# A change to a kernel

A Trainium2 kernel in Tile for eight cores. Each change is traced through the code before it is run; then its result is given, and at the end why.

## The inputs

From the reference program:

~~~python
D_MODEL = 1024
BATCH = 1
SEQ = 256
DEPTH = 2
GRID_W = 64
NA_HEADS = 4
NA_HEAD_DIM = 64
NA_KH = 8
NA_KW = 16
NA_QB = 16
MLA_HEADS = 4
MLA_Q_LORA = 256
MLA_KV_LORA = 128
MLA_NOPE = 64
MLA_ROPE = 32
MLA_V = 64
GQA_HEADS = 8
GQA_KV_HEADS = 2
GQA_HEAD_DIM = 64
N_BRANCHES = 3
FFN_HIDDEN = -(-8 * D_MODEL // (3 * 256)) * 256
Q_BLOCK = 128
ROPE_THETA = 10000.0
AXIAL_THETA = 10000.0
NORM_EPS = 1e-6
N_MOD = 6
kernel_name = "hybrid_na_mla_gqa_encoder"
_drawn_inputs = setup_float32
def setup_float32(seed: int = 0) -> dict:
    key = jax.random.key(0)
    ks = jax.random.split(key, 24)
    f32 = jnp.float32
    def w(k, shape, fan_in):
        return jax.random.normal(k, shape, f32) * fan_in ** -0.5
    def gain(k, shape):
        return 1.0 + 0.02 * jax.random.normal(k, shape, f32)
    L, D = DEPTH, D_MODEL
    return {
        "x": jax.random.normal(ks[0], (BATCH, SEQ, D), f32),
        "c": jax.random.normal(ks[1], (BATCH, D), f32),
        "ada_w": w(ks[2], (L, D, N_MOD * D), D),
        "ada_b": 0.02 * jax.random.normal(ks[3], (L, N_MOD * D), f32),
        "norm_mix_g": gain(ks[4], (L, D)),
        "norm_ffn_g": gain(ks[5], (L, D)),
        "w_in": w(ks[6], (L, D, _in_cols()), D),
        "na_rpb": 0.1 * jax.random.normal(ks[7], (L, NA_HEADS, 2 * NA_KH - 1, 2 * NA_KW - 1), f32),
        "mla_q_norm_g": gain(ks[8], (L, MLA_Q_LORA)),
        "mla_kv_norm_g": gain(ks[9], (L, MLA_KV_LORA)),
        "mla_w_uq": w(ks[10], (L, MLA_Q_LORA, MLA_HEADS * (MLA_NOPE + MLA_ROPE)), MLA_Q_LORA),
        "mla_w_ukv": w(ks[11], (L, MLA_KV_LORA, MLA_HEADS * (MLA_NOPE + MLA_V)), MLA_KV_LORA),
        "gqa_q_norm_g": gain(ks[12], (L, GQA_HEAD_DIM)),
        "gqa_k_norm_g": gain(ks[13], (L, GQA_HEAD_DIM)),
        "w_br_na": w(ks[14], (L, NA_HEADS * NA_HEAD_DIM, D), NA_HEADS * NA_HEAD_DIM),
        "w_br_mla": w(ks[15], (L, MLA_HEADS * MLA_V, D), MLA_HEADS * MLA_V),
        "w_br_gqa": w(ks[16], (L, GQA_HEADS * GQA_HEAD_DIM, D), GQA_HEADS * GQA_HEAD_DIM),
        "w_out": w(ks[17], (L, D, D), D),
        "ffn_w_gate_up": w(ks[18], (L, D, 2 * FFN_HIDDEN), D),
        "ffn_w_down": w(ks[19], (L, FFN_HIDDEN, D), FFN_HIDDEN),
        "final_norm_g": gain(ks[20], (D,)),
    }
def setup_float32(seed=0):
    import zlib
    import numpy as np
    out = dict(_drawn_inputs(seed))
    spreads = {}
    factors = {'norm_mix_g': 6.47,
     'norm_ffn_g': 3.02,
     'na_rpb': 4.574,
     'mla_q_norm_g': 8.0,
     'mla_kv_norm_g': 8.0,
     'gqa_q_norm_g': 8.0,
     'gqa_k_norm_g': 8.0,
     'final_norm_g': 2.969}
    for name, (base, spread) in spreads.items():
        noise = np.random.default_rng([zlib.crc32(name.encode()), seed]).standard_normal(out[name].shape)
        drawn = base * np.exp(spread * noise) if base else spread * noise
        out[name] = __import__('jax').numpy.asarray(drawn.astype(out[name].dtype))
    for name, factor in factors.items():
        out[name] = (out[name] * factor).astype(out[name].dtype)
    return out
def setup_inputs():
    return {k: jnp.asarray(v).astype(jnp.bfloat16) for k, v in setup_float32(0).items()}
~~~

## The kernel

This version passes the check below. Parts that the changes do not touch are left out, as marked.

~~~python
import numpy as np
import ml_dtypes
from concourse import mybir
import concourse.bass as bass
BF = mybir.dt.bfloat16
F16 = mybir.dt.float16
F32 = mybir.dt.float32
ACT = mybir.ActivationFunctionType
ALU = mybir.AluOpType
AX = mybir.AxisListType
ALL8 = ("core_a", "core_b", "hbm")
L, S, D = 2, 256, 1024
FH = 352
EPS = 1e-6
C_QN, C_QG, C_CQ, C_CKV, C_KR, C_KG, C_KN, C_VG, C_VN = 0, 64, 192, 448, 576, 608, 672, 736, 800
WCOLS = 864
XS = 1.0 / 16
def input_shard_spec():
    return {
        "c": (None, ALL8),
        "ada_w": (None, ALL8, None),
        "w_br_na": (None, None, ALL8),
        "w_br_mla": (None, None, ALL8),
        "w_br_gqa": (None, None, ALL8),
        "w_out": (None, None, ALL8),
        "ffn_w_down": (None, None, ALL8),
    }
def _tables():
# ... lines 29 to 33 left out
    def group(pos):
        ang = (pos[:, None].astype(np.float32) * inv[None, :].astype(np.float32)).astype(np.float64)
        c, s = np.cos(ang), np.sin(ang)
        return np.concatenate([c, c], 1), np.concatenate([-s, s], 1)
    ct, st = group(pos_t)
# ... lines 39 to 42 left out
    for half in range(2):
        for tab, kr, gq in ((cos[0], ct, cg), (cos[1], st, sg)):
            for ch in range(2):
                tab[half, :, ch * 96:ch * 96 + 32] = kr[ch * 128:(ch + 1) * 128]
# ... lines 47 to 52 left out
    for half in range(2):
        tr[half, 0:32] = ct[half * 128:(half + 1) * 128].T
        tr[half, 32:64] = st[half * 128:(half + 1) * 128].T
    c = np.arange(64)
    ws = np.clip(c - 8, 0, 48)
    valid = (c[None, :] >= ws[:, None]) & (c[None, :] < ws[:, None] + 16)
    vflip = valid[::-1]
    m = np.tile(vflip, (2, 4)).astype(np.float32)
# ... lines 61 to 69 left out
def kernel(tc, ins, outs):
    nc = tc.nc
    ins = {k: v if isinstance(v, bass.AP) else v[:] for k, v in ins.items()}
    pe, dve, act, pool_e, sp = nc.tensor, nc.vector, nc.scalar, nc.gpsimd, nc.sync
    nat_np, tr_np, mask_np, ij_np = _tables()
# ... lines 75 to 79 left out
    with contextlib.ExitStack() as es:
        cp = es.enter_context(tc.sbuf_pool(name="cp", bufs=1))
        wk = es.enter_context(tc.sbuf_pool(name="wk", bufs=1))
        pp = es.enter_context(tc.psum_pool(name="pp", bufs=1))
        ET = mybir.EngineType
        es.enter_context(tc.manual_schedule(engines={ET.Activation, ET.PE, ET.DVE, ET.Pool, ET.SP}))
        def bank(i, shape, dt=F32, name="bk"):
            return pp.tile(shape, dt, name=name, tag=f"b{i}")
        def dma(out, in_, eng=None):
            in_ = in_ if isinstance(in_, bass.AP) else in_[:]
            (eng or sp).dma_start(out=out, in_=in_)
        def tables(name):
            act.preload_act_table_set(name)
        SILU, LNEXP = "silu_and_others", "natural_log_exp_and_others"
        xn = cp.tile([128, 2, D], BF, name="xn")
# ... lines 95 to 97 left out
        HC = (118, 117, 117)
# ... lines 99 to 103 left out
        ccol = cp.tile([128, 1], BF, name="ccol")
        dma(ccol[:], ins["c"].rearrange("o d -> d o"))
        ij = cp.tile([128, 2, 128], BF, name="ij")
        dma(ij[:], ij_d[:])
        adap = []
        def load_ada(l, q):
            adap.append(cp.tile([128, 2048], BF, name=f"ada{l}{q}", tag="adap", bufs=5))
            n = 1024 if l + q == 0 else 512
            for o in range(0, 2048, n):
                dma(adap[-1][:, o:o + n], ins["ada_w"][l][:, 2048 * q + o:2048 * q + o + n])
        load_ada(0, 0)
        vec = cp.tile([128, 2, 128], BF, name="vec")
# ... lines 116 to 132 left out
        gr = cp.tile([1, 2, L, 64], BF, name="gr")
# ... lines 134 to 137 left out
        ones = cp.tile([128, 512], BF, name="ones")
        dve.memset(ones[:], 1.0)
        ones32 = cp.tile([128, 128], F32, name="ones32")
        dve.memset(ones32[:], 1.0)
        epst = cp.tile([128, 2], F32, name="epst")
        dve.memset(epst[:, 0:1], EPS)
        dve.memset(epst[:, 1:2], EPS * XS * XS)
        def warm(n):
            ps = bank(7, [128, 512])
            for _ in range(n):
                pe.matmul(ps[:], lhsT=ones[:, 0:128], rhs=ones[:], start=True, stop=True)
        warm(9)
        ppid = pe.partition_id()
# ... lines 151 to 154 left out
        def load_attn(l, qs):
            W = ins["w_in"][l].rearrange("(k p) f -> p k f", p=128)
            if wq[l] is None:
                wq[l] = cp.tile([128, 8, WCOLS], BF, name=f"wq{l}")
# ... lines 159 to 171 left out
        def load_v(l):
            W = ins["w_in"][l].rearrange("(k p) f -> p k f", p=128)
            t2 = ins["w_in"][l][:, 1696:1952].rearrange("(k p) (t f) -> p k t f", p=128, t=2)
            w = wq[l]
            for q in range(1 + l):
                ks = slice(4 * q, 4 * q + 4) if l else slice(0, 8)
                dma(w[:, ks, C_VG:C_VG + 64], t2[:, ks, 1, bass.ds(hk * 64, 64)])
                dma(w[:, ks, C_VN:C_VN + 64], W[:, ks, bass.ds(h * 64 + 512, 64)])
        def load_small(l):
            wukv[l] = cp.tile([128, 128], BF, name=f"wukv{l}")
            dma(wukv[l][:], ins["mla_w_ukv"][l][:, bass.ds(h * 128, 128)])
            wuq[l] = cp.tile([128, 2, 96], BF, name=f"wuq{l}")
            dma(wuq[l][:], ins["mla_w_uq"][l].rearrange("(k p) f -> p k f", p=128)[:, :, bass.ds(h * 96, 96)])
            rb[l] = cp.tile([128, 4, 64], BF, name=f"rb{l}")
            rp = ins["na_rpb"]
            for i in range(2):
                src = bass.AP(rp.tensor, l * 1860 + (5 - i) * 31 - 48,
                              [[465, 4], [62, 2], [1, 64], [31, 4], [1, 64]])
                dma(rb[l][64 * i:64 * i + 64],
                    src[bass.ds(h, 1), bass.ds(hh, 1)].rearrange("a b p r c -> (a b p) r c"))
        def load_gate(l):
            wgt[l] = cp.tile([128, 8, 3, 128], BF, name=f"wgt{l}", tag="wgt")
            W = ins["w_in"][l].rearrange("(k p) f -> p k f", p=128)
            for b in range(3):
                for q in range(2):
                    ks = slice(4 * q, 4 * q + 4)
                    dma(wgt[l][:, ks, b], W[:, ks, bass.ds(spid * 128 + (1952 + 1024 * b), 128)])
        def load_out(l):
            wbn[l] = cp.tile([128, 4, 128], BF, name=f"wbn{l}")
            dma(wbn[l][0:64], ins["w_br_na"][l].rearrange("(h p) f -> p h f", p=64))
            dma(wbn[l][64:128], ins["w_br_mla"][l].rearrange("(h p) f -> p h f", p=64))
            wbg[l] = cp.tile([128, 4, 128], BF, name=f"wbg{l}")
            wg_ = ins["w_br_gqa"][l].rearrange("(h p) f -> p h f", p=128)
            for q in range(2):
                dma(wbg[l][:, 2 * q:2 * q + 2], wg_[:, 2 * q:2 * q + 2])
            wo[l] = cp.tile([128, 8, 128], BF, name=f"wo{l}")
            w_ = ins["w_out"][l].rearrange("(k p) f -> p k f", p=128)
            for q in range(4):
                dma(wo[l][:, 2 * q:2 * q + 2], w_[:, 2 * q:2 * q + 2])
        def load_gu(l, qs):
            if wgu[l] is None:
                wgu[l] = cp.tile([128, 8, 2, FH], BF, name=f"wgu{l}", tag="wgu")
            W = ins["ffn_w_gate_up"][l].rearrange("(k p) f -> p k f", p=128)
            for gq in qs:
                g, q = gq // 4, gq % 4
                ks = slice(2 * q, 2 * q + 2)
                dma(wgu[l][:, ks, g], W[:, ks, bass.ds(spid * FH + 2816 * g, FH)])
        def load_down(l):
            wdn[l] = cp.tile([128, 8, 3, 128], BF, name=f"wdn{l}", tag="big3")
            wd = ins["ffn_w_down"][l].rearrange("(r q) f -> r q f", r=8)
            for q in range(4):
                rs_ = slice(2 * q, 2 * q + 2)
                dma(wdn[l][0:117, rs_].rearrange("p r c f -> p r (c f)"),
                    wd[rs_, 0:351].rearrange("r (n c) f -> n r (c f)", c=3))
            dma(wdn[l][117:118, :, 0], wd[:, 351:352].rearrange("r n f -> n r f"))
        load_attn(0, range(2))
        nat = cp.tile([128, 2, 320], F32, name="nat")
        for q in range(2):
            dma(nat[:, q], nat_d[bass.ds(half, 1)].rearrange("o p t c -> (o p) t c")[:, q])
        xo = cp.tile([128, 2, 128], BF, name="xo")
        dma(xo[:], ins["x"][0].rearrange("(t p) d -> p t d", p=128)[:, :, bass.ds(spid * 128, 128)])
        load_small(0)
        trt = cp.tile([128, 128], F32, name="trt")
        dma(trt[64:128, :], tr_d[bass.ds(half, 1)].rearrange("o p c -> (o p) c"))
        mask = cp.tile([128, 2, 64], BF, name="mask")
# ... lines 237 to 241 left out
        def pair(nm, shape, dt=F16):
            return [cp.tile(shape, dt, name=f"{nm}{l}") for l in range(L)]
        XW = 264
        mod0a = cp.tile([128, 8, 16], F32, name="mod0a")
        mod0b = cp.tile([128, 8, 32], F32, name="mod0b")
        mod1a = cp.tile([128, 8, 16], F32, name="mod1a")
        mod1b = cp.tile([128, 8, 32], F32, name="mod1b")
        both = lambda nm, shape: [cp.tile(shape, F16, name=nm)] * L
# ... lines 250 to 253 left out
        h1 = [cp.tile([128, 8, (XW, 256)[u]], F16, name=f"h1{u}") for u in range(2)]
        sall = [cp.tile([8, 256], F32, name=f"sall{i}") for i in range(3)]
        stok = cp.tile([128, 8, 2], F32, name="stok")
        fin = cp.tile([128, 8, 2, 128], F16, name="fin")
        shared = [mod0a, mod0b, mod1a, mod1b, oall[0], mall[0], xall[0]] + [a[0] for a in aall] + h1 + sall + [stok, fin]
        NS = 23
# ... lines 260 to 262 left out
        def gather(dst, src, pat="R p f -> S p R f"):
            s = cc.sems[next(sem_i)]
            inc = cc.remote_dma_broadcast_einops(dst, src, remote_sem=s, repeat=pat)
            cc.wait_inc(s, inc, acquire=[dst])
        def bc(ap_, shape):
            return ap_.broadcast_to(shape)
        def stt(out, in0, scalar, in1, op0, op1, eng=None, **kw):
            (eng or dve).scalar_tensor_tensor(out, in0, scalar, in1, op0, op1, **kw)
        flat = lambda a: a.rearrange("p a b -> p (a b)")
        sc = cp.tile([128, 4], F32, name="sc")
        dve.tensor_scalar(sc[:, 0:1], ccol[:], -80.0, None, ALU.max)
        act.activation(sc[:, 1:2], sc[:, 0:1], ACT.Exp, scale=-1.0)
        dve.tensor_scalar(sc[:, 2:3], sc[:, 1:2], 1.0, None, ALU.add)
        dve.reciprocal(sc[:, 2:3], sc[:, 2:3])
        dve.tensor_tensor(sc[:, 3:4], sc[:, 2:3], ccol[:], ALU.mult)
        cs = cp.tile([128, 2], BF, name="cs")
# ... lines 279 to 281 left out
        id32 = cp.tile([128, 128], F32, name="id32")
        dve.tensor_copy(id32[:], ident)
        ssx = cp.tile([128, 2], F32, name="ssx")
        junk = [wk.tile([128, D], BF, name="junk", tag=("P", "PT")[t]) for t in range(2)]
        act.activation(junk[0][:], xn[:, 0], ACT.Square, accum_out=ssx[:, 0:1])
        act.activation(junk[1][:], xn[:, 1], ACT.Square, accum_out=ssx[:, 1:2])
        xT = [bank(i, [128, 4, 256], BF) for i in range(2)]
        for j in range(8):
            for t in range(2):
                pe.transpose(xT[j // 4][:, j % 4, 128 * t:128 * t + 128], xn[:, t, 128 * j:128 * j + 128], ident)
        def mod_mm(ws, b):
            n = 16 * len(ws)
            ps = bank(b, [128, n, 2])
            for j in range(n):
                pe.matmul(ps[:, j], lhsT=ws[j // 16][:, 128 * (j % 16):128 * (j % 16) + 128], rhs=cs[:],
                          start=True, stop=True)
            return ps
        def mod_send(ps, n, dst):
            m = wk.tile([128, n], F32, name=f"mp{n}")
            dve.tensor_reduce(out=m[:], in_=ps[:], axis=AX.X, op=ALU.add)
            gather(dst[:], m[:])
        mods = pair("mods", [128, 48], F32)
        def mod_sum(src, l, o, n):
            r_ = wk.tile([128, n], F32, name=f"mr{n}")
            dve.tensor_reduce(out=r_[:], in_=src[:].rearrange("p r f -> p f r"), axis=AX.X, op=ALU.add)
            b0 = rows["ada_b"] + 48 * l + o
            dve.tensor_tensor(mods[l][:, o:o + n], r_[:], vt[:, b0:b0 + n], ALU.add)
        ps_m = mod_mm(adap[0:1], 3)
        mod_send(ps_m, 16, mod0a)
        dg32 = cp.tile([128, 2, 128], F32, name="dg32")
        for t in range(2):
            dve.tensor_scalar(dg32[:, t], id32[:], ssx[:, t:t + 1], None, ALU.mult)
        ps_s = bank(4, [128, 256])
        pe.matmul(ps_s[:], lhsT=ones32[:], rhs=flat(dg32[:]), start=True, stop=True)
        lnx = wk.tile([128, 256], F32, name="lnr")
        act.activation(lnx[:], ps_s[:], ACT.Ln, bias=epst[:, 0:1], scale=1.0 / D)
        R0 = wk.tile([128, 256], F32, name="Rf", tag="Rf")
        act.activation(R0[:], lnx[:], ACT.Exp, scale=-0.5)
        vps = bank(2, [128, 2, 128], BF)
        for i in range(2):
            pe.transpose(vps[:, i], vec[:, i], ident)
        vt = cp.tile([128, 256], F32, name="vt")
        dve.tensor_copy(vt[:], flat(vps[:]))
        id16 = cp.tile([128, 128], F16, name="id16")
        dve.tensor_copy(id16[:], ident)
        warm(8)
        grow = [None] * L
        def prep_gain(l):
            grow[l] = cp.tile([1, 2, 320], BF, name=f"grow{l}")
            g_ = grow[l]
            pool_e.memset(g_[:], 1.0)
            for q in range(2):
                for (o, n, src) in ((32, 1, 1), (128, 1, 1), (192, 2, 0)):
                    for p_ in range(2 if q else 1):
                        i_ = gr[:, src, l]
                        o_ = g_[:, q, o:o + 64 * n].rearrange("o (n c) -> o n c", n=n)
# ... lines 338 to 344 left out
        A0 = cp.tile([128, 8], F32, name="A0")
        stt(A0[:], mods[0][:, 8:16], 1.0, vt[:, rows["mix"]:rows["mix"] + 8], ALU.add, ALU.mult)
        h0 = [cp.tile([128, 8, 256], F16, name=f"h0{u}") for u in range(2)]
        hf = cp.tile([128, 8, 256], F32, name="hf", tag="big3")
        for j in range(8):
            stt(hf[:, j], xT[j // 4][:, j % 4], A0[:, j:j + 1], R0[:], ALU.mult, ALU.mult)
            act.activation(h0[0][:, j], hf[:, j], ACT.Identity, bias=mods[0][:, j:j + 1])
        for j in range(8):
            if j != 6:
                stt(h0[1][:, j], hf[:, j], mods[0][:, j:j + 1], h0[0][:, j], ALU.add, ALU.subtract)
            else:
                pool_e.tensor_scalar(hf[:, j], hf[:, j], mods[0][:, j:j + 1], None, ALU.add)
                pool_e.tensor_tensor(h0[1][:, j], hf[:, j], h0[0][:, j], ALU.subtract)
        Aown, gown = [[None, None] for _ in range(L)], [[None, None] for _ in range(L)]
        def own_cols_a():
            Aown[1][0] = cp.tile([128, 1], F32, name="Aown10")
            g0 = rows["mix"] + 8
            t_ = wk.tile([128, 8], F32, name="aown")
            stt(t_[:], mods[1][:, 8:16], 1.0, vt[:, g0:g0 + 8], ALU.add, ALU.mult)
            dve.tensor_scalar(Aown[1][0][:], t_[:, bass.ds(dpid, 1)], XS, None, ALU.mult)
        def own_cols(l, i):
            b = 24 * i
            if i == 1:
                Aown[l][i] = cp.tile([128, 1], F32, name=f"Aown{l}{i}")
                g0 = rows[("mix", "ffn")[i]] + 8 * l
                t_ = wk.tile([128, 8], F32, name="aown")
                stt(t_[:], mods[l][:, b + 8:b + 16], 1.0, vt[:, g0:g0 + 8], ALU.add, ALU.mult)
                dve.tensor_scalar(Aown[l][i][:], t_[:, bass.ds(dpid, 1)], XS, None, ALU.mult)
            gown[l][i] = cp.tile([128, 1], F32, name=f"gown{l}{i}")
            dve.tensor_scalar(gown[l][i][:], mods[l][:, b + 16:b + 24][:, bass.ds(dpid, 1)],
                              0.5 if i == 0 else 1.0, None, ALU.mult)
        btok = cp.tile([128, WCOLS], F32, name="btok")
        bb = cp.tile([128, 8, 128], F16, name="bb")
        def attn_bias_rows():
            dve.tensor_copy(bb[:], bc(mods[1][:, 0:8].unsqueeze(2), [128, 8, 128]))
            dve.tensor_scalar(h1[0][:, :, 256:257], mods[1][:, 0:8].unsqueeze(2), 0.5, None, ALU.mult)
        def ffn_bias(l):
            dve.tensor_copy(xall[l][:, :, 256:257], mods[l][:, 24:32].unsqueeze(2))
        def attn_bias_tok(a, n, b):
            ps = bank(b, [128, n])
            def mm(ks):
                for k in ks:
                    pe.matmul(ps[:], lhsT=bb[:, k], rhs=wq[1][:, k, a:a + n], start=k == 0, stop=k == 7)
            return mm, lambda: dve.tensor_copy(btok[:, a:a + n], ps[:])
        cosg, sing, wuqg, wukvg, rbm = ([None] * L for _ in range(5))
        def prep_tab(l, b):
            tabs = []
            for q in range(2):
                ps = bank(b + q, [128, 320])
                pe.matmul(ps[:], lhsT=ones[0:1, 0:128], rhs=grow[l][:, q], start=True, stop=True)
                t_ = cp.tile([128, 320], F32, name=f"tab{l}{q}")
                dve.tensor_tensor(t_[:], ps[:], nat[:, q], ALU.mult)
                tabs.append(t_)
            cosg[l], sing[l] = tabs
        def prep_w(l):
            wukvg[l] = cp.tile([128, 128], F32, name=f"wukvg{l}")
            r = rows["mkv"] + l
            pool_e.tensor_scalar(wukvg[l][:], wukv[l][:], vt[:, r:r + 1], None, ALU.mult)
            wuqg[l] = cp.tile([128, 2, 128], F32, name=f"wuqg{l}")
            sc_ = 96.0 ** -0.5
            for k in range(2):
                g = vt[:, rows["mq"] + 2 * l + k:rows["mq"] + 2 * l + k + 1]
                pool_e.tensor_scalar(wuqg[l][:, k, 0:96], wuq[l][:, k], g, sc_, ALU.mult, ALU.mult)
                for p_ in range(2):
                    pool_e.tensor_copy(wuqg[l][:, k, 96 + 16 * p_:112 + 16 * p_],
                                       wuqg[l][:, k, 80 - 16 * p_:96 - 16 * p_])
        def prep_mask(l):
            rbm[l] = cp.tile([128, 256], BF, name=f"rbm{l}")
            t_ = wk.tile([128, 256], BF, name="rbt")
            mk = lambda i: bc(mask[:, i].unsqueeze(1), [128, 4, 64])
            t3 = t_[:].rearrange("p (r c) -> p r c", r=4)
            pool_e.tensor_tensor(t3, rb[l][:], mk(0), ALU.mult)
            pool_e.tensor_tensor(rbm[l][:].rearrange("p (r c) -> p r c", r=4), t3, mk(1), ALU.add)
        def rstd_tile(sa, b):
            ps = bank(b, [128, 256])
            pe.matmul(ps[:], lhsT=ones32[0:8, :], rhs=sa[:], start=True, stop=True)
            l_ = wk.tile([128, 256], F32, name="lnr")
            act.activation(l_[:], ps[:], ACT.Ln, bias=epst[:, 1:2], scale=XS * XS / D)
            r_ = wk.tile([128, 256], F32, name="Rf", tag="Rf")
            act.activation(r_[:], l_[:], ACT.Exp, scale=-0.5)
            return r_
        def rstd_tok(sa, own, b):
            ps = bank(b, [128, 2])
            for t in range(2):
                pe.matmul(ps[:, t:t + 1], lhsT=sa[:, 128 * t:128 * t + 128], rhs=ones32[0:8, 0:1], start=True, stop=True)
            l_ = wk.tile([128, 2], F32, name="lnt")
            act.activation(l_[:], ps[:, 0:2], ACT.Ln, bias=epst[:, 1:2], scale=XS * XS / D)
            r_ = wk.tile([128, 3], F32, name="rtok")
            act.activation(r_[:, 0:2], l_[:], ACT.Exp, scale=-0.5)
            if own:
                dve.tensor_copy(r_[:, 2:3], r_[:, bass.ds(dhalf, 1)])
            return r_
        xres = cp.tile([128, 256], F32, name="xres")
        def attention(l, H, sa):
            w = wq[l]
            own = bass.ds(phalf, 128)
            chunk = [slice(0, 128), slice(128, 256)]
            pc = [bank(2, [128, 288]), bank(3, [128, 288])]
            po = bank(5, [128, 448])
            lhs = lambda u, k, i: H[u][:, k, own] if i == 2 else H[u][:, k, chunk[i]]
            out = (pc[0], pc[1], po)
            cols = (slice(448, 736), slice(448, 736), slice(0, 448))
            lo = ((0, 224), (0, 224), (64, 448))
            order = [(k, i) for k in range(8) for i in range(3)] if l == 0 else [(k, i) for i in range(3) for k in range(8)]
            for k, i in order:
                pe.matmul(out[i][:], lhsT=lhs(0, k, i), rhs=w[:, k, cols[i]], start=k == 0, stop=False)
            R = None
            if l == 0:
                prep_tab(0, 6)
                xps = bank(4, [128, 2, 128], BF)
                for t in range(2):
                    pe.transpose(xps[:, t], xo[:, t], ident)
                dve.tensor_copy(xres[:], flat(xps[:]))
                prep_w(0)
                prep_mask(0)
            def lo_mm(i, ks=range(8)):
                for k in ks:
                    a, b = lo[i]
                    pe.matmul(out[i][:, a:b], lhsT=lhs(1, k, i), rhs=w[:, k, cols[i].start + a:cols[i].start + b],
                              start=False, stop=k == 7)
# ... lines 465 to 467 left out
            lo_mm(1)
            def ev(out, in_, r, col):
                n = in_.shape[-1]
                if l > 0:
                    stt(out, in_, rt[:, r:r + 1], btok[:, col:col + n], ALU.mult, ALU.add)
                else:
                    dve.tensor_copy(out, in_)
            def evs(out, in_, r):
                if l > 0:
                    act.activation(out, in_, ACT.Copy, scale=rt[:, r:r + 1])
                else:
                    act.copy(out, in_)
            T = wk.tile([128, 320], F32, name="T", tag="T")
            ckv = wk.tile([128, 2, 128], F32, name="ckv", tag="ckv")
            K2 = wk.tile([128, 2, 128], F32, name="K2", tag="K2")
            KG = wk.tile([128, 2, 128], F32, name="KG", tag="KG")
            cq = wk.tile([128, 256], F32, name="cq", tag="cq")
            qn = wk.tile([128, 64], F32, name="qn")
            vv = wk.tile([128, 2, 128], F16, name="vv")
            st = wk.tile([128, 8], F32, name="st")
            rs = wk.tile([128, 8], F32, name="rs")
            rs2 = wk.tile([128, 4], F32, name="rs2")
            lnst = wk.tile([128, 8], F32, name="lnst")
            j1 = wk.tile([128, 256], F32, name="j1")
            j2 = wk.tile([128, 64], F32, name="j2")
            ra = wk.tile([128, 320], F32, name="ra", tag="ra")
            rbb = wk.tile([128, 320], F32, name="rbb", tag="rbb")
            v4 = lambda x, a, b: x[:, a:b].rearrange("p (g a b) -> p g a b", a=2, b=16)
            def rope_sin(a, b):
                for q in range(2):
                    pool_e.tensor_tensor(v4(rbb, a, b)[:, :, q], v4(T, a, b)[:, :, 1 - q], v4(sing[l], a, b)[:, :, q],
                                         ALU.mult)
            dve.memset(rs[:, 4:5], 1.0)
            ktmp = wk.tile([128, 2, 64], F32, name="ktmp")
            for t in range(2):
                o = 96 * t
                s2 = slice(2 * t, 2 * t + 2)
                ev(ckv[:, t], pc[t][:, 0:128], t, C_CKV)
                act.activation(j1[:, 0:128], ckv[:, t], ACT.Square, scale=128.0 ** -0.5,
                               accum_out=st[:, 2 * t + 1:2 * t + 2])
                ev(T[:, o:o + 96], pc[t][:, 128:224], t, C_KR)
                rope_sin(o, o + 96)
                kg = T[:, o + 32:o + 96]
                stt(j2[:], kg, 1.0 / 64, kg, ALU.mult, ALU.mult, accum_out=st[:, 2 * t:2 * t + 1])
                act.activation(lnst[:, s2], st[:, s2], ACT.Ln, bias=epst[:, 0:1])
                act.activation(rs2[:, s2], lnst[:, s2], ACT.Exp, scale=-0.5)
                evs(K2[:, t, 0:64], pc[t][:, 224:288], t)
                dve.tensor_tensor(ra[:, o:o + 96], T[:, o:o + 96], cosg[l][:, o:o + 96], ALU.mult)
# ... lines 516 to 518 left out
            for t in range(2):
# ... lines 520 to 522 left out
                dve.tensor_scalar(KG[:, t].rearrange("p (a b) -> p a b", a=2),
                                  bc(ktmp[:, t].unsqueeze(1), [128, 2, 64]), rs2[:, 2 * t:2 * t + 1], None, ALU.mult)
            p_t, p_k2, p_kg = (bank(b_, [128, 2, 128]) for b_ in (0, 1, 6))
            def k_transposes(t):
                pe.transpose(p_t[:, t], ckv[:, t], id32[:])
                pe.transpose(p_k2[:, t], K2[:, t], id32[:])
                pe.transpose(p_kg[:, t], KG[:, t], id32[:])
# ... lines 530 to 533 left out
            ckvT = wk.tile([128, 256], F32, name="ckvT")
            act.copy(ckvT[:], flat(p_t[:]))
            ev(T[:, 192:320], po[:, 64:192], 2, C_QG)
            rope_sin(192, 320)
            ev(cq[:], po[:, 192:448], 2, C_CQ)
            ev(qn[:], po[:, 0:64], 2, C_QN)
            p_k = bank(2, [64, 256])
            pe.matmul(p_k[:], lhsT=wukvg[l][:, 0:64], rhs=ckvT[:], start=True, stop=True)
            act.activation(j1[:], cq[:], ACT.Square, scale=1.0 / 16, accum_out=st[:, 5:6])
            p_cq = bank(3, [128, 3, 128])
            for i in range(2):
                pe.transpose(p_cq[:, i], cq[:, 128 * i:128 * i + 128], id32[:])
            pe.transpose(p_cq[0:64, 2], qn[:], id32[:])
            dve.tensor_tensor(ra[:, 192:320], T[:, 192:320], cosg[l][:, 192:320], ALU.mult)
            knT = wk.tile([64, 256], F32, name="knT", tag="knT")
            dve.tensor_copy(knT[:], flat(p_k2[0:64]))
            qr = wk.tile([128, 128], F32, name="qr")
            dve.tensor_tensor(qr[:], ra[:, 192:320], rbb[:, 192:320], ALU.add)
            cqT = wk.tile([128, 2, 128], F32, name="cqT")
            kfT = wk.tile([128, 256], F32, name="kfT", tag="kfT")
            kgT = wk.tile([128, 256], F32, name="kgT", tag="kgT")
            qfT = wk.tile([128, 128], F32, name="qfT")
            qnT = wk.tile([64, 128], F32, name="qnT")
            qgT = wk.tile([128, 128], F32, name="qgT")
            act.mul(qnT[:], p_cq[0:64, 2], 0.125)
            act.copy(cqT[:], p_cq[:, 0:2])
            act.copy(kfT[64:128], flat(p_k2[64:128]))
            act.copy(kgT[:], flat(p_kg[:]))
            p_q2 = bank(5, [128, 128])
            pe.transpose(p_q2[:], qr[:], id32[:])
            p_s = [bank(b_, [128, 256]) for b_ in (7, 0, 3, 1)]
            pe.matmul(p_s[0][:], lhsT=jblk, rhs=rbm[l][:], start=True, stop=False)
            pe.matmul(p_s[0][:], lhsT=qnT[:], rhs=knT[:], start=False, stop=True)
            dve.tensor_copy(qgT[:], p_q2[:])
            dve.tensor_copy(kfT[0:64], p_k[:])
            p_q = bank(4, [128, 128])
            for i in range(2):
                pe.matmul(p_q[:], lhsT=wuqg[l][:, i], rhs=cqT[:, i], start=i == 0, stop=i == 1)
            dve.tensor_tensor(qfT[64:128], p_q[64:128], trt[64:128], ALU.mult)
            act.copy(qfT[0:64], p_q[0:64])
            for i in range(2):
                pe.matmul(p_s[2 + i][:], lhsT=qgT[64 * i:64 * i + 64], rhs=kgT[64 * i:64 * i + 64], start=True, stop=True)
            pe.matmul(p_s[1][:], lhsT=qfT[:], rhs=kfT[:], start=True, stop=True)
            pv = bank(4, [128, 3, 128])
            for t in range(2):
                for k in range(8):
                    pe.matmul(pv[:, t], lhsT=H[0][:, k, chunk[t]], rhs=w[:, k, 736:864], start=k == 0, stop=k == 7)
            for t in range(2):
                pe.matmul(pv[:, 2, 64 * t:64 * t + 64], lhsT=ckvT[:, 128 * t:128 * t + 128], rhs=wukvg[l][:, 64:128],
                          start=True, stop=True)
            GW = 257 if l else 256
            pgs = [bank(b_, [128, GW]) for b_ in (6, 7, 4)]
            ps_b = mod_mm(adap[1:3] if l == 0 else adap[4:6], 5)
            def gate_mm(b, ks=range(8)):
                for k in ks:
                    pe.matmul(pgs[b][:], lhsT=wgt[l][:, k, b], rhs=H[0][:, k, 0:GW], start=k == 0, stop=k == 7)
            for i in range(2):
                qg = T[:, 192 + 64 * i:256 + 64 * i]
                stt(j2[:], qg, 1.0 / 64, qg, ALU.mult, ALU.mult, accum_out=st[:, 6 + i:7 + i])
            act.activation(lnst[:, 5:8], st[:, 5:8], ACT.Ln, bias=epst[:, 0:1])
            act.activation(rs[:, 5:8], lnst[:, 5:8], ACT.Exp, scale=-0.5)
            P = wk.tile([128, 4, 256], F16, name="P", tag="P")
            sums = wk.tile([128, 4], F32, name="sums")
            mx = wk.tile([128, 4], F32, name="mx")
            nb = wk.tile([128, 4], F32, name="nb")
            rsu = wk.tile([128, 4], F32, name="rsu")
            PT = wk.tile([128, 4, 2, 128], F16, name="PT", tag="PT")
            vm = wk.tile([128, 2, 64], F16, name="vm")
            p_pt = [bank(b_, [128, 2, 2, 128], F16) for b_ in (2, 3, 6)]
            def smax(i):
                dve.tensor_reduce(out=mx[:, i:i + 1], in_=p_s[i][:], axis=AX.X, op=ALU.max)
                stt(nb[:, i:i + 1], mx[:, i:i + 1], -1.0, rs[:, 4 + i:5 + i], ALU.mult, ALU.mult)
                act.activation(P[:, i], p_s[i][:], ACT.Exp, bias=nb[:, i:i + 1], scale=rs[:, 4 + i:5 + i],
                               accum_out=sums[:, i:i + 1])
            def snorm(i):
                dve.reciprocal(rsu[:, i:i + 1], sums[:, i:i + 1])
                dve.tensor_scalar(P[:, i], P[:, i], rsu[:, i:i + 1], None, ALU.mult)
                for t in range(2):
                    pe.transpose(ppt[i][:, t], P[:, i, 128 * t:128 * t + 128], id16[:])
            ppt = {0: p_pt[0][:, 0], 2: p_pt[0][:, 1], 3: p_pt[1][:, 0], 1: p_pt[2][:, 0]}
            smax(0)
            smax(2)
            smax(3)
            smax(1)
            snorm(0)
            snorm(2)
            snorm(3)
            snorm(1)
            act.copy(PT[:, 0], ppt[0])
            act.copy(PT[:, 2], ppt[2])
            for t in range(2):
                ev(vv[:, t], pv[:, t], t, C_VG)
            act.copy(PT[:, 3], ppt[3])
            act.copy(flat(vm[:]), pv[:, 2])
            dve.tensor_copy(PT[:, 1], ppt[1])
            if l > 0:
                R = rstd_tile(sa, 1)
            p_o = bank(0, [128, 2, 128])
            V = [lambda t: vv[:, t, 64:128], lambda t: vm[:, t], lambda t: vv[:, t, 0:64], lambda t: vv[:, t, 0:64]]
            for i in (0, 2, 3, 1):
                for t in range(2):
                    pe.matmul(p_o[64 * (i % 2):64 * (i % 2) + 64, i // 2], lhsT=V[i](t), rhs=PT[:, i, t],
                              start=t == 0, stop=t == 1)
            oT = wk.tile([128, 2, 128], F16, name="oT")
            dve.tensor_copy(oT[:], p_o[:])
            gather(oall[l][:].rearrange("p r a b -> p r (a b)"), flat(oT[:]))
            gate_mm(0)
            if l == 0:
                hold(oT[0:1, 0, 0:1])
                load_gu(0, range(6))
            tables(SILU)
            mod_send(ps_b, 32, (mod0b, mod1b)[l])
            gate_mm(1)
            gate_mm(2)
            gb = wk.tile([128, 3], F32, name="gb")
            out = []
            for b in range(3):
                t_ = wk.tile([128, 256], F32, name=f"gate{b}")
                if l > 0:
                    g_ = wk.tile([128, 256], F32, name="graw", bufs=2)
                    dve.tensor_copy(gb[:, b:b + 1], pgs[b][:, 256:257])
                    dve.tensor_tensor(g_[:], pgs[b][:, 0:256], R[:], ALU.mult)
                    act.activation(t_[:], g_[:], ACT.Tanh, bias=gb[:, b:b + 1], scale=0.5)
                else:
                    act.activation(t_[:], pgs[b][:], ACT.Tanh, scale=0.5)
                out.append(t_)
            return out
        def pre_scale(a, l, i):
            xA = wk.tile([128, 256], F32, name="xA")
            gA = wk.tile([128, 1], F32, name="gA")
            dve.tensor_scalar(xA[:], xres[:], a, None, ALU.mult)
            dve.tensor_scalar(gA[:], gown[l][i][:], a, None, ALU.mult)
            return lambda out, ps: stt(out, ps, gA[:, 0:1], xA[:], ALU.mult, ALU.add)
        def add_res(l, i, ps):
            stt(xres[:], ps, gown[l][i][:, 0:1], xres[:], ALU.mult, ALU.add)
        def squares():
            sq = wk.tile([128, 256], F32, name="sq")
            act.activation(sq[:], xres[:], ACT.Square)
            ps = bank(6, [1, 256])
            pe.matmul(ps[:], lhsT=ones32[:, 0:1], rhs=sq[:], start=True, stop=True)
            row = wk.tile([1, 256], F32, name="ssrow", bufs=2)
            act.copy(row[:], ps[:])
            return row
        load_out(0)
        load_small(1)
        load_ada(1, 0)
        holds = cp.tile([1, 8], F16, name="holds")
        holdf = cp.tile([1, 1], F32, name="holdf")
        def hold32(t):
            dma(holdf[:], t)
        hold_i = iter(range(8))
        def hold(t):
            i = next(hold_i)
            dma(holds[:, i:i + 1], t)
        H, sa = h0, None
        for l in range(L):
            gt = attention(l, H, sa)
            if l == 0:
                prep_gain(1)
                gfin = cp.tile([128, 1], F32, name="gfin")
                f0 = rows["fin"]
                dve.tensor_scalar(gfin[:], vt[:, f0:f0 + 8][:, bass.ds(dpid, 1)], XS, None, ALU.mult)
            O = oall[l]
            p_n, p_m, p_g = bank(2, [128, 256]), bank(3, [128, 256]), bank(5, [128, 256])
            for hd in range(4):
                pe.matmul(p_n[:], lhsT=wbn[l][0:64, hd], rhs=O[0:64, 2 * hd:2 * hd + 2, 0, :], start=hd == 0, stop=hd == 3)
            for hd in range(4):
                pe.matmul(p_m[:], lhsT=wbn[l][64:128, hd], rhs=O[64:128, 2 * hd:2 * hd + 2, 0, :], start=hd == 0, stop=hd == 3)
            for hd in range(4):
                pe.matmul(p_g[:], lhsT=wbg[l][:, hd], rhs=O[:, 2 * hd:2 * hd + 2, 1, :], start=hd == 0, stop=hd == 3)
            ms = []
            for b, p_ in enumerate((p_n, p_m, p_g)):
                m_ = wk.tile([128, 256], F32, name=f"mg{b}", tag=("ckv", "K2", "cq")[b])
                stt(m_[:], gt[b][:], 1.0, p_[:], ALU.add, ALU.mult)
                ms.append(m_)
                if b == 1:
                    m01 = wk.tile([128, 256], F32, name="m01", tag="KG")
                    dve.tensor_tensor(m01[:], ms[0][:], ms[1][:], ALU.add)
            mg = wk.tile([128, 256], F16, name="mg")
# ... lines 713 to 715 left out
            if l == 0:
# ... lines 717 to 722 left out
                ffn_bias(0)
                mod_send(mod_mm(adap[3:4], 0), 16, mod1a)
                warm(8)
            else:
                mod_sum(mod1b, 1, 16, 32)
                for i in range(2):
# ... lines 729 to 731 left out
            scaled = pre_scale(Aown[l][1][:, 0:1], l, 0)
            p_y = bank(2, [128, 256])
            for r in range(8):
                pe.matmul(p_y[:], lhsT=wo[l][:, r], rhs=mall[l][:, r], start=r == 0, stop=r == 7)
            xa = wk.tile([128, 256], F16, name="xa")
# ... lines 737 to 742 left out
            if l == 0:
# ... lines 744 to 749 left out
                warm(5)
            else:
                warm(8)
            X = xall[l]
            R = None
            bk = ((0, 1), (2, 5), (0, 1))
            p_d = bank(3, [128, 256])
            for c in range(3):
                n = HC[c]
                pg, pu = bank(bk[c][0], [128, 257]), bank(bk[c][1], [128, 257])
                bgu = wk.tile([128, 2], F32, name="bgu", bufs=3)
                for p_, g in ((pg, 0), (pu, 1)):
                    for k in range(8):
                        pe.matmul(p_[0:n], lhsT=wgu[l][:, k, g, c::3], rhs=X[:, k, 0:257], start=k == 0, stop=k == 7)
                    if R is None:
                        R = rstd_tile(sall[2 * l], 4)
                        tables(SILU)
                tg = wk.tile([128, 256], F32, name="tg", tag=("kfT", "knT", "kgT")[c])
                dve.tensor_copy(bgu[0:n, 0:1], pg[0:n, 256:257])
                dve.tensor_tensor(tg[0:n], pg[0:n, 0:256], R[0:n], ALU.mult)
                sl = wk.tile([128, 256], F32, name="sl", bufs=2)
                act.activation(sl[0:n], tg[0:n], ACT.Silu, bias=bgu[0:n, 0:1])
                tu = wk.tile([128, 256], F32, name="tu", tag=("T", "ra", "rbb")[c])
                act.copy(bgu[0:n, 1:2], pu[0:n, 256:257])
                dve.tensor_tensor(tu[0:n], pu[0:n, 0:256], R[0:n], ALU.mult)
                a_ = wk.tile([128, 256], F16, name=f"act{c}")
                stt(a_[0:n], tu[0:n], bgu[0:n, 1:2], sl[0:n], ALU.add, ALU.mult)
                gather(aall[c][l][0:n], a_[0:n])
            tables(LNEXP)
            if l == 0:
# ... lines 780 to 785 left out
            def down(c):
                n = HC[c]
                for r in range(8):
                    pe.matmul(p_d[:], lhsT=wdn[l][0:n, r, c], rhs=aall[c][l][0:n, r],
                              start=c == 0 and r == 0, stop=c == 2 and r == 7)
            down(0)
            down(1)
            if l == 0:
                warm(1)
            else:
                warm(3)
            scaled = pre_scale(Aown[1][0][:, 0:1] if l == 0 else gfin[:, 0:1], l, 1)
            down(2)
            if l == 0:
                xs = wk.tile([128, 2, 256], F16, name="xs")
# ... lines 801 to 803 left out
                add_res(0, 1, p_d[:])
                stt(xs[:, 1], xres[:], A1, xs[:, 0], ALU.mult, ALU.subtract)
                hold(xs[0:1, 1, 0:1])
                load_gate(1)
# ... lines 808 to 822 left out
        sq = wk.tile([128, 256], F32, name="sq")
        act.activation(sq[:], xres[:], ACT.Square)
        xg = wk.tile([128, 256], F16, name="xg")
        scaled(xg[:], p_d[:])
        ps_s = bank(6, [128, 2])
        for t in range(2):
            pe.matmul(ps_s[:, t:t + 1], lhsT=sq[:, 128 * t:128 * t + 128], rhs=ones32[:, 0:1], start=True, stop=True)
        sst = wk.tile([128, 2], F32, name="sst")
        act.copy(sst[:], ps_s[:])
        gather(stok[:], sst[:])
        p_f = bank(0, [128, 2, 128], F16)
        for t in range(2):
            pe.transpose(p_f[:, t], xg[:, 128 * t:128 * t + 128], id16[:])
        yf = wk.tile([128, 256], F16, name="yf")
        dve.tensor_copy(yf[:], flat(p_f[:]))
        gather(fin[:].rearrange("p r t f -> p r (t f)"), yf[:])
        ssum = wk.tile([128, 2], F32, name="ssum")
        dve.tensor_reduce(out=ssum[:], in_=stok[:].rearrange("p r t -> p t r"), axis=AX.X, op=ALU.add)
        rt = wk.tile([128, 2], F32, name="rtf")
        act.activation(ssum[:], ssum[:], ACT.Ln, bias=epst[:, 1:2], scale=XS * XS / D)
        act.activation(rt[:], ssum[:], ACT.Exp, scale=-0.5)
        for t in range(2):
            ob = wk.tile([128, 8, 128], BF, name=f"ob{t}", tag=("P", "PT")[t])
            dve.tensor_scalar(ob[:], fin[:, :, t], rt[:, t:t + 1], None, ALU.mult)
            dma(outs[0][0][128 * t:128 * t + 128, :], ob[:].rearrange("p r f -> p (r f)"), sp if t == 0 else act)
~~~

## The check

Each version is built for the chip and then run in the instruction-level simulator with its race detector on. The run must end, and the outputs must be finite and agree with the reference within bounds. A version can fail by a data race, a semaphore race, a deadlock, NaN or inf, wrong values, a read of memory that it has not written, or a refusal by the build. The simulator fills memory that was never written with NaN and refuses most reads of bytes that still belong to an earlier tile. Tile gives a tile its slot at its first write; tiles of one tag take their slots in the order in which the code first writes them, while other ready work may be reordered; a deadlock over slots is found when the kernel is built. The race detector takes semaphore waits and drains, with what follows from them, as order. Queue order serves between TensorE's matmuls and transposes, except in the row-tile case below; on another engine it does not order a compute instruction's write after an earlier compute instruction's read, whatever the distance. It also counts as data races, when nothing orders them, two engines on one PSUM bank and 32-partition quadrant, reads included; two matmuls from different row tiles of one tiling mode into one bank and quadrant; and two Pool instructions in which different Q7 cores both read or both write the same 16 partitions, the cores being counted from each operand's start partition. A wait on an engine's compute instruction covers its earlier compute instructions. Most reads of SBUF or PSUM bytes last written under another tensor's name are refused, padding included.

## Change 1, to the kernel above

~~~diff
--- before.py
+++ after.py
@@ -289,10 +289,11 @@
         for j in range(8):
             for t in range(2):
                 pe.transpose(xT[j // 4][:, j % 4, 128 * t:128 * t + 128], xn[:, t, 128 * j:128 * j + 128], ident)
-        def mod_mm(ws, b):
+        def mod_mm(ws, b, js=None, ps=None):
             n = 16 * len(ws)
-            ps = bank(b, [128, n, 2])
-            for j in range(n):
+            if ps is None:
+                ps = bank(b, [128, n, 2])
+            for j in js or range(n):
                 pe.matmul(ps[:, j], lhsT=ws[j // 16][:, 128 * (j % 16):128 * (j % 16) + 128], rhs=cs[:],
                           start=True, stop=True)
             return ps
@@ -549,6 +550,9 @@
             dve.tensor_copy(knT[:], flat(p_k2[0:64]))
             qr = wk.tile([128, 128], F32, name="qr")
             dve.tensor_tensor(qr[:], ra[:, 192:320], rbb[:, 192:320], ALU.add)
+            for i in range(2):
+                qg = T[:, 192 + 64 * i:256 + 64 * i]
+                stt(j2[:], qg, 1.0 / 64, qg, ALU.mult, ALU.mult, accum_out=st[:, 6 + i:7 + i])
             cqT = wk.tile([128, 2, 128], F32, name="cqT")
             kfT = wk.tile([128, 256], F32, name="kfT", tag="kfT")
             kgT = wk.tile([128, 256], F32, name="kgT", tag="kgT")
@@ -559,6 +563,8 @@
             act.copy(cqT[:], p_cq[:, 0:2])
             act.copy(kfT[64:128], flat(p_k2[64:128]))
             act.copy(kgT[:], flat(p_kg[:]))
+            act.activation(lnst[:, 5:8], st[:, 5:8], ACT.Ln, bias=epst[:, 0:1])
+            act.activation(rs[:, 5:8], lnst[:, 5:8], ACT.Exp, scale=-0.5)
             p_q2 = bank(5, [128, 128])
             pe.transpose(p_q2[:], qr[:], id32[:])
             p_s = [bank(b_, [128, 256]) for b_ in (7, 0, 3, 1)]
@@ -566,6 +572,20 @@
             pe.matmul(p_s[0][:], lhsT=qnT[:], rhs=knT[:], start=False, stop=True)
             dve.tensor_copy(qgT[:], p_q2[:])
             dve.tensor_copy(kfT[0:64], p_k[:])
+            P = wk.tile([128, 4, 256], F16, name="P", tag="P")
+            sums = wk.tile([128, 4], F32, name="sums")
+            mx = wk.tile([128, 4], F32, name="mx")
+            nb = wk.tile([128, 4], F32, name="nb")
+            rsu = wk.tile([128, 4], F32, name="rsu")
+            PT = wk.tile([128, 4, 2, 128], F16, name="PT", tag="PT")
+            vm = wk.tile([128, 2, 64], F16, name="vm")
+            p_pt = [bank(b_, [128, 2, 2, 128], F16) for b_ in (2, 3, 6)]
+            def smax(i):
+                dve.tensor_reduce(out=mx[:, i:i + 1], in_=p_s[i][:], axis=AX.X, op=ALU.max)
+                stt(nb[:, i:i + 1], mx[:, i:i + 1], -1.0, rs[:, 4 + i:5 + i], ALU.mult, ALU.mult)
+                act.activation(P[:, i], p_s[i][:], ACT.Exp, bias=nb[:, i:i + 1], scale=rs[:, 4 + i:5 + i],
+                               accum_out=sums[:, i:i + 1])
+            smax(0)
             p_q = bank(4, [128, 128])
             for i in range(2):
                 pe.matmul(p_q[:], lhsT=wuqg[l][:, i], rhs=cqT[:, i], start=i == 0, stop=i == 1)
@@ -583,48 +603,36 @@
                           start=True, stop=True)
             GW = 257 if l else 256
             pgs = [bank(b_, [128, GW]) for b_ in (6, 7, 4)]
-            ps_b = mod_mm(adap[1:3] if l == 0 else adap[4:6], 5)
+            mws = adap[1:3] if l == 0 else adap[4:6]
+            ps_b = mod_mm(mws, 5, range(16))
             def gate_mm(b, ks=range(8)):
                 for k in ks:
                     pe.matmul(pgs[b][:], lhsT=wgt[l][:, k, b], rhs=H[0][:, k, 0:GW], start=k == 0, stop=k == 7)
-            for i in range(2):
-                qg = T[:, 192 + 64 * i:256 + 64 * i]
-                stt(j2[:], qg, 1.0 / 64, qg, ALU.mult, ALU.mult, accum_out=st[:, 6 + i:7 + i])
-            act.activation(lnst[:, 5:8], st[:, 5:8], ACT.Ln, bias=epst[:, 0:1])
-            act.activation(rs[:, 5:8], lnst[:, 5:8], ACT.Exp, scale=-0.5)
-            P = wk.tile([128, 4, 256], F16, name="P", tag="P")
-            sums = wk.tile([128, 4], F32, name="sums")
-            mx = wk.tile([128, 4], F32, name="mx")
-            nb = wk.tile([128, 4], F32, name="nb")
-            rsu = wk.tile([128, 4], F32, name="rsu")
-            PT = wk.tile([128, 4, 2, 128], F16, name="PT", tag="PT")
-            vm = wk.tile([128, 2, 64], F16, name="vm")
-            p_pt = [bank(b_, [128, 2, 2, 128], F16) for b_ in (2, 3, 6)]
-            def smax(i):
-                dve.tensor_reduce(out=mx[:, i:i + 1], in_=p_s[i][:], axis=AX.X, op=ALU.max)
-                stt(nb[:, i:i + 1], mx[:, i:i + 1], -1.0, rs[:, 4 + i:5 + i], ALU.mult, ALU.mult)
-                act.activation(P[:, i], p_s[i][:], ACT.Exp, bias=nb[:, i:i + 1], scale=rs[:, 4 + i:5 + i],
-                               accum_out=sums[:, i:i + 1])
             def snorm(i):
                 dve.reciprocal(rsu[:, i:i + 1], sums[:, i:i + 1])
                 dve.tensor_scalar(P[:, i], P[:, i], rsu[:, i:i + 1], None, ALU.mult)
                 for t in range(2):
                     pe.transpose(ppt[i][:, t], P[:, i, 128 * t:128 * t + 128], id16[:])
             ppt = {0: p_pt[0][:, 0], 2: p_pt[0][:, 1], 3: p_pt[1][:, 0], 1: p_pt[2][:, 0]}
-            smax(0)
             smax(2)
             smax(3)
             smax(1)
+            act.copy(flat(vm[:]), pv[:, 2])
+            if l == 0:
+                for t in range(2):
+                    act.copy(vv[:, t], pv[:, t])
             snorm(0)
             snorm(2)
+            mod_mm(mws, 5, range(16, 32), ps_b)
             snorm(3)
+            gate_mm(0, range(2))
             snorm(1)
+            if l > 0:
+                for t in range(2):
+                    ev(vv[:, t], pv[:, t], t, C_VG)
             act.copy(PT[:, 0], ppt[0])
             act.copy(PT[:, 2], ppt[2])
-            for t in range(2):
-                ev(vv[:, t], pv[:, t], t, C_VG)
             act.copy(PT[:, 3], ppt[3])
-            act.copy(flat(vm[:]), pv[:, 2])
             dve.tensor_copy(PT[:, 1], ppt[1])
             if l > 0:
                 R = rstd_tile(sa, 1)
@@ -637,7 +645,7 @@
             oT = wk.tile([128, 2, 128], F16, name="oT")
             dve.tensor_copy(oT[:], p_o[:])
             gather(oall[l][:].rearrange("p r a b -> p r (a b)"), flat(oT[:]))
-            gate_mm(0)
+            gate_mm(0, range(2, 8))
             if l == 0:
                 hold(oT[0:1, 0, 0:1])
                 load_gu(0, range(6))
@@ -697,7 +705,6 @@
             p_n, p_m, p_g = bank(2, [128, 256]), bank(3, [128, 256]), bank(5, [128, 256])
             for hd in range(4):
                 pe.matmul(p_n[:], lhsT=wbn[l][0:64, hd], rhs=O[0:64, 2 * hd:2 * hd + 2, 0, :], start=hd == 0, stop=hd == 3)
-            for hd in range(4):
                 pe.matmul(p_m[:], lhsT=wbn[l][64:128, hd], rhs=O[64:128, 2 * hd:2 * hd + 2, 0, :], start=hd == 0, stop=hd == 3)
             for hd in range(4):
                 pe.matmul(p_g[:], lhsT=wbg[l][:, hd], rhs=O[:, 2 * hd:2 * hd + 2, 1, :], start=hd == 0, stop=hd == 3)
@@ -770,7 +777,7 @@
                 sl = wk.tile([128, 256], F32, name="sl", bufs=2)
                 act.activation(sl[0:n], tg[0:n], ACT.Silu, bias=bgu[0:n, 0:1])
                 tu = wk.tile([128, 256], F32, name="tu", tag=("T", "ra", "rbb")[c])
-                act.copy(bgu[0:n, 1:2], pu[0:n, 256:257])
+                dve.tensor_copy(bgu[0:n, 1:2], pu[0:n, 256:257])
                 dve.tensor_tensor(tu[0:n], pu[0:n, 0:256], R[0:n], ALU.mult)
                 a_ = wk.tile([128, 256], F16, name=f"act{c}")
                 stt(a_[0:n], tu[0:n], bgu[0:n, 1:2], sl[0:n], ALU.add, ALU.mult)
~~~

### Trace

1. The diff, hunk by hunk.
 - `mod_mm` gains `js` and `ps`: a caller may write part of the columns, or go on in a tile it already has.
 - The query sum of squares (`j2`, `st[:, 6:8]`) moves up to just after `qr`.
 - `lnst[:, 5:8]` and `rs[:, 5:8]` move up to after `act.copy(kgT...)`.
 - The tiles `P`, `sums`, `mx`, `nb`, `rsu`, `PT`, `vm`, `p_pt` (banks 2, 3, 6) and `smax` move before `p_q`, and `smax(0)` is called there.
 - `ps_b` (bank 5) is written in two halves, columns 0 to 15 and 16 to 31, the second after `snorm(2)`.
 - `gate_mm(0)` is split: k = 0, 1 between `snorm(3)` and `snorm(1)`, and k = 2..7 after the gather of `oT`. It writes `pgs[0]`.
 - The copies of `vm` and `vv` move; at l = 0 `vv` is copied on ScalarE.
 - The `p_n` and `p_m` matmuls interleave (banks 2 and 3).
 - One `bgu` copy moves from ScalarE to VectorE.

2. `mod_mm`. `for j in js or range(n)`: `range(16)` and `range(16, 32)` are non-empty, so both are taken. With two weight tiles n = 32, and the tile is [128, 32, 2] F32, 256 bytes of one bank. Trip j = 0 uses `ws[0][:, 0:128]`; j = 15 uses `ws[0][:, 1920:2048]`; j = 16 uses `ws[1][:, 0:128]`; j = 31 uses `ws[1][:, 1920:2048]`. Each column pair is written with `start=True`, which clears bits but leaves data, as the Trainium skill's PSUM page states, and no column accumulates afterwards. All 32 are written before `mod_send(ps_b, 32, ...)` reads them. The other calls keep the defaults. This closes.

3. The moved statistics. Is `T[:, 192:320]` written before the moved `stt`? `ev(T[:, 192:320], po[:, 64:192], 2, C_QG)` stands earlier. `st[:, 5:6]` comes from the Square over `cq`, also earlier, and `st[:, 6:8]` from the moved loop. So Ln over `st[:, 5:8]` finds all three columns. `rs[:, 4:5]` is the memset to 1.0, which `smax(0)` uses as its scale. Tile draws the cross-engine waits from these tile accesses.

4. Early `smax(0)`. It reads `p_s[0]` (bank 7), whose two matmuls, `jblk`/`rbm` and `qnT`/`knT`, stand above the call. `mx`, `nb`, `P` and `sums` are created above it. The next tile on bank 7 is `pgs[1]`, first written by `gate_mm(1)`, far later. `P` has tag "P"; its earlier users (`junk[0]`, or layer 0's `P`) have no access after this point in layer order. This closes on the printed lines.

5. The `vv` and `vm` copies. `pv` (bank 4) is written for all three slots before `pgs` is created. The copies come before `pgs[2]` is first written by `gate_mm(2)`. At l = 0 `act.copy(vv[:, t], pv[:, t])` is the same plain copy that `ev` makes on VectorE, and ScalarE may read PSUM. Layer 1 keeps `ev` with `rt` and `btok`. This holds.

6. The second half of `mod_mm` on bank 5. Bank 5 in order of first write: `po`, `p_q2`, `ps_b`, then `p_g` after attention. `p_q2` is read by the `qgT` copy before `ps_b` starts. Between the two halves no other tile of tag b5 is written, so `ps_b` simply keeps its slot. No obstacle here.

7. The split gate matmul on bank 6. The tiles are `pgs = [bank(b_, [128, GW]) for b_ in (6, 7, 4)]`, so `pgs[0]` has tag b6, and `p_pt = [bank(b_, ...) for b_ in (2, 3, 6)]`, so `p_pt[2]` has tag b6 too. The pool is `pp` with `bufs=1`: one slot for the tag.
 First writes on b6 in layer 0's attention after `prep_tab(0, 6)`, which uses banks 6 and 7, are as follows. `p_kg` is written in `k_transposes` and read by `act.copy(kgT[:], flat(p_kg[:]))`, then free. Before the change `snorm(1)` wrote `p_pt[2]`, `dve.tensor_copy(PT[:, 1], ppt[1])` read it last, and only then `gate_mm(0)` wrote `pgs[0]`.
 Now `gate_mm(0, range(2))` stands ahead of `snorm(1)`, so `pgs[0]` takes the slot first. Next is `snorm(1)`, with `ppt[1] = p_pt[2][:, 0]`: its transposes are the first write of `p_pt[2]`, on the same tag. Can the slot be free by then?

8. What frees `pgs[0]`? A tile is released after all its accessors. Those of `pgs[0]` are matmuls k = 0, 1, then `gate_mm(0, range(2, 8))` after the `oT` gather, then the Tanh activation (at l = 1 also the `gb` copy and the `tensor_tensor` with `R`). All of k = 2..7 come after `snorm(1)` in TensorE's code order.
 `manual_schedule` names `ET.PE` among its engines, so these matmuls are not moved ahead of the transposes.
 The cycle: the transposes of `snorm(1)` wait for the release of `pgs[0]`; the release waits for matmuls k = 2..7; those stand behind the transposes on TensorE.

9. Could slot order be reversed, with `p_pt[2]` first? Tiles of one tag are first written in code order, and the code writes `pgs[0]` first. Nor would reversal help: `pgs[0]`'s k = 0, 1 would then have to wait for the `PT[:, 1]` copy, which depends on transposes behind them in the TensorE queue. `p_pt[2]` has no second slot, and both halves of the accumulation go to one tile, so its lifetime spans `snorm(1)` in both layers.

10. The remaining hunks. `p_n` and `p_m` interleave on different row tiles (partitions 0 to 63 and 64 to 127) but in banks 2 and 3, so the row-tile rule of one bank is not touched; each still runs hd = 0..3 with `start` and `stop` at its ends. The `bgu` copy on VectorE reads `pu` from PSUM in F32, which is legal, and the later `stt` takes the scalar on the same engine under Tile's wait.

11. Weighing. The only fault found is the interval of `pgs[0]` wrapped around the first write of `p_pt[2]` on tag b6. It does not depend on data or timing, and already occurs in layer 0. A slot that cannot be released before its waiter runs is a deadlock, which is found when the kernel is built. The forecast is that the change stops there, before any value is computed.

Verdict before the run: it deadlocks (chance of passing: 3 in 100).

### Result

The version deadlocked.

~~~text
concourse.bass_interp.DeadlockException: Deadlock detected!
Tile bk_554 (needed by I-649, InstMatmult from kernel.py::615) is waiting for a slot of tag 'b6' of pool 'pp' (bufs=1); all of that tag's slots are held by bk_585.
If the tiles on a line above must be live at the same time, raise bufs= for their tag or give some of them another tag.
Core 0, ins I-650, InstMatmult from kernel.py::615 deadlocked waiting for instruction I-649, InstMatmult from kernel.py::615 to start in instruction I-650
Core 0, ins I-654, InstTensorCopy from kernel.py::636 deadlocked waiting for instruction I-650, InstMatmult from kernel.py::615 to complete in instruction I-654
Core 0, ins I-654, InstTensorCopy from kernel.py::636 deadlocked waiting for instruction I-649, InstMatmult from kernel.py::615 to complete in instruction I-654
Core 0, ins I-656, InstMatmult from kernel.py::643 deadlocked waiting for instruction I-650, InstMatmult from kernel.py::615 to start in instruction I-656
Core 0, ins I-657, InstMatmult from kernel.py::643 deadlocked waiting for instruction I-656, InstMatmult from kernel.py::643 to start in instruction I-657
Core 0, ins I-658, InstMatmult from kernel.py::643 deadlocked waiting for instruction I-657, InstMatmult from kernel.py::643 to start in instruction I-658
Core 0, ins I-660, InstMatmult from kernel.py::643 deadlocked waiting for instruction I-657, InstMatmult from concourse/kernel
~~~

## Trying a fix

Steps 7 and 8 found it: `bk_554` is `p_pt[2]`, wanted by I-649, `snorm(1)`'s first transpose at line 615; `bk_585`, the holder of `b6`, is `pgs[0]`. The repair frees bank 6 of `ppt[1]`; `p_pt[1][:, 1]` is unused, and the early gate matmuls stay.

~~~diff
--- before.py
+++ after.py
@@ -580,5 +580,5 @@
             PT = wk.tile([128, 4, 2, 128], F16, name="PT", tag="PT")
             vm = wk.tile([128, 2, 64], F16, name="vm")
-            p_pt = [bank(b_, [128, 2, 2, 128], F16) for b_ in (2, 3, 6)]
+            p_pt = [bank(b_, [128, 2, 2, 128], F16) for b_ in (2, 3)]
             def smax(i):
                 dve.tensor_reduce(out=mx[:, i:i + 1], in_=p_s[i][:], axis=AX.X, op=ALU.max)
@@ -614,5 +614,5 @@
                 for t in range(2):
                     pe.transpose(ppt[i][:, t], P[:, i, 128 * t:128 * t + 128], id16[:])
-            ppt = {0: p_pt[0][:, 0], 2: p_pt[0][:, 1], 3: p_pt[1][:, 0], 1: p_pt[2][:, 0]}
+            ppt = {0: p_pt[0][:, 0], 2: p_pt[0][:, 1], 3: p_pt[1][:, 0], 1: p_pt[1][:, 1]}
             smax(2)
             smax(3)
~~~

`pgs[0]` then follows only `p_kg`, whose reader is the `kgT` copy, so nothing on `b6` waits behind it. Both halves of `p_pt[1]` fill 1024 of bank 3's 2048 bytes. The new risk is ScalarE reading `ppt[3]` and VectorE reading `ppt[1]` in one bank; they share a tile, so Tile orders them, without a cycle. A fault hidden behind the deadlock, or in left-out lines, remains possible but less likely. Chance of passing: 87 in 100.

The patched version passed the check.

The pass confirms that the slot cycle is gone and that no hidden fault stops the check; no hunk was tested alone, and the patched version was not run on a chip. The patch cures the fault and keeps every hunk, but the `PT[:, 3]` and `PT[:, 1]` copies, now on one bank, may no longer overlap. "nothing on `b6` waits behind it" is false: later tiles of that tag do, layer 1's `p_kg` among them, harmlessly.

## Why change 1 failed

The rule is one slot per tag until the tile is released; it comes from `bufs=1` in the code and from the message. Before the change all of `gate_mm(0)` stood after the `PT[:, 1]` copy, the last read of the other tile on b6. So neither tile's life wrapped around the other's first write.

On a chip. The build stops while the instructions are being ordered, so no program exists and nothing reaches a chip.

The trace in hindsight. Steps 7 and 8 decided it, and the message bears them out.

One detail of step 8 is false: at l = 1 the Tanh reads `g_` and `gb`, so there `pgs[0]` is read only by the `gb` copy and the `tensor_tensor` with `R`. At layer 0, where the cycle already closes, the Tanh does read it.

The patched version carries the other hunks unchanged, so the doubts closed in steps 2 to 6 and 10 are settled for the check, though only for all the hunks together: the two-part `mod_mm`, the earlier statistics, the early `smax(0)`, the moved `vv` and `vm` copies, the interleaved `p_n` and `p_m`, and the `bgu` copy on VectorE. The calls of `k_transposes` are not among the printed lines, so step 7's account of `p_kg` rests in part on left-out ones; the lines of the cycle itself are printed.

To carry over. When a tile's first write is moved earlier and its tag has no slot to spare, as with `bufs=1`, list every tile of the same tag first written between its new first write and its last access. If an in-order engine must pass such a write before the earlier tile can be released, the build deadlocks.
